# A change to a kernel

A Trainium2 kernel in raw Bass. Each change is traced through the code before it is run; then its result is given, and at the end why.

## The inputs

From the reference program:

~~~python
D_MODEL = 1024
BATCH = 1
SEQ = 256
DEPTH = 1
CHUNK = 64
Q_BLOCK = 128
N_MEM = 256
EPS = 1e-6
SB_HD = 128
SB_HEADS = D_MODEL // SB_HD
SB_W = SB_HEADS * SB_HD
ML_HEADS = 4
ML_HD = D_MODEL // ML_HEADS
ML_W = ML_HEADS * ML_HD
X_HEADS = 4
X_HD = D_MODEL // X_HEADS
X_W = X_HEADS * X_HD
CONV_W = 4
D_FF = 4 * D_MODEL
N_BRANCH = 3
IN_SIZES = (SB_W, SB_W, SB_W, ML_W, ML_W, ML_W, ML_W, ML_HEADS, ML_HEADS, X_W, N_BRANCH * D_MODEL)
IN_SPLITS = tuple(int(v) for v in np.cumsum(IN_SIZES)[:-1])
N_IN = int(sum(IN_SIZES))
HEAD_DIM = 64
N_ATT_HEADS = 12
ATT_WIDTH = N_ATT_HEADS * HEAD_DIM
DILATED_PATTERNS = ((128, 1), (512, 4), (2048, 16))
ATT_BLOCK = 128
SSM_EXPAND = 2
SSM_INNER = SSM_EXPAND * D_MODEL
SSM_HEAD_DIM = 64
SSM_HEADS = SSM_INNER // SSM_HEAD_DIM
SSM_GROUPS = 8
SSM_STATE = 128
SSM_CONV = 4
SSM_CHUNK = 128
CONV_DIM = SSM_INNER + 2 * SSM_GROUPS * SSM_STATE
FFN_HIDDEN = 4 * D_MODEL
N_BRANCHES = 2
IN_PROJ_WIDTH = sum(IN_SPLITS_2)
def setup_inputs(seed=0):
    out = dict(first_inputs(seed))
    for name, value in second_inputs(seed + 1).items():
        if name != "x":
            out[name + "_2"] = value
    return out
def setup_inputs(seed=0):
    import zlib
    import numpy as np
    out = dict(_drawn_inputs(seed))
    spreads = {}
    factors = {'g_mix': 3.634,
     'b_gate': 8.0,
     'conv_b': 64.0,
     'ml_norm_g': 40.872,
     'g_mem': 8.0,
     'q_norm_g': 8.0,
     'k_norm_g': 8.0,
     'g_mlp': 8.453,
     'b_gate_2': 200.0,
     'conv_b_2': 200.0,
     'norm_mix_pre_w_2': 8.0,
     'dt_bias_2': 3.97,
     'd_skip_2': 64.0,
     'ssm_norm_w_2': 64.0,
     'norm_mix_post_w_2': 64.0,
     'norm_ffn_pre_w_2': 64.0,
     'norm_ffn_post_w_2': 64.0,
     'a_log_2': 3.349}
    for name, (base, spread) in spreads.items():
        noise = np.random.default_rng([zlib.crc32(name.encode()), seed]).standard_normal(out[name].shape)
        drawn = base * np.exp(spread * noise) if base else spread * noise
        out[name] = jnp.asarray(drawn.astype(out[name].dtype))
    for name, factor in factors.items():
        out[name] = (out[name] * factor).astype(out[name].dtype)
    return out
~~~

## The kernel

This version passes the check below. Parts that the changes do not touch are left out, as marked.

~~~python
import concourse.bass as bass
from concourse import mybir
from contextlib import ExitStack
FP32 = mybir.dt.float32
FP32R = mybir.dt.float32r
ALU = mybir.AluOpType
ACT = mybir.ActivationFunctionType
AXX = mybir.AxisListType.X
P = 128
T = 256
D = 1024
KT = D // P
# ... lines 13 to 22 left out
    before = [sum(filled[v] for v in range(u % SLOTS, u, SLOTS)) for u in range(len(filled))]
# ... lines 24 to 35 left out
H0, M0, Y0 = 0, 8, 16
YSB, YML, YX = Y0, Y0 + 8, Y0 + 16
YAT, YSS = Y0, Y0 + 6
U0 = 8
SQ = 4400
# ... lines 41 to 64 left out
def build(nc, a, out):
    ctx = ExitStack()
    with ctx:
# ... lines 68 to 70 left out
        def S(name):
            if name not in sems:
                sems[name] = ctx.enter_context(nc.semaphore(name))
            return sems[name]
# ... lines 75 to 79 left out
        res = sb("res", [P, KT, T])
        mix = sb("mix", [P, KT, T])
        cst = sb("cst", [P, 3 * P + 2 * 384])
        ident, ones, later = (cst[:, n * P:(n + 1) * P] for n in range(3))
# ... lines 84 to 89 left out
        arena = sb("arena", [P, 7600])
        ps = ctx.enter_context(nc.psum_tensor("ps", [P, 8, 512], FP32))
        col = param_columns()
        def cells(at, *dims):
            n = 1
            for d in dims:
                n *= d
            v = arena[:, at:at + n]
            if len(dims) == 2:
                return v.rearrange("p (a b) -> p a b", a=dims[0])
            if len(dims) == 3:
                return v.rearrange("p (a b c) -> p a b c", a=dims[0], b=dims[1])
            return v
        def bank(b, *dims):
            v = ps[:, b, :]
            if len(dims) == 3:
                return v[:, 0:dims[0] * dims[1] * dims[2]].rearrange("p (a b c) -> p a b c", a=dims[0], b=dims[1])
            if len(dims) == 2:
                return v[:, 0:dims[0] * dims[1]].rearrange("p (a b) -> p a b", a=dims[0])
            return v[:, 0:dims[0]]
# ... lines 110 to 113 left out
        def need(eng, name, n):
            if n > 0:
                eng.wait_ge(S(name), n)
# ... lines 117 to 138 left out
        def split_hi(act, u):
            s, n = u % SLOTS, u // SLOTS
            act.wait_ge(S(f"w_in{s}"), n * 32 + (32 if s else 0))
            need(act, f"unit{s}", n)
# ... lines 143 to 148 left out
        def finished(eng, u):
            eng.wait_ge(S(f"unit{u % SLOTS}"), u // SLOTS + 1)
# ... lines 151 to 156 left out
        def products(pe, u, o, at, tok, nk=KT, out_=None, start=True, stop=True, lo=None):
            s = u % SLOTS
            dst = unit_bank(u)[:, o] if out_ is None else out_
            for k in range(nk):
# ... lines 161 to 163 left out
                for m, (wt, xt) in enumerate(((w_hi, x_hi), (w_hi, x_lo), (w_lo, x_hi))):
# ... lines 165 to 168 left out
                    last = nc.tensor.matmul(dst, l, r, start=start and k == 0 and m == 0,
                                            stop=stop and k == nk - 1 and m == 2)
            return last
        def thin_products(dst, c0, n, at):
            for k in range(KT):
                c = slice(k * 40 + c0, k * 40 + c0 + n)
                for m, (wt, xt) in enumerate(((thin_hi, x_hi), (thin_hi, x_lo), (thin_lo, x_hi))):
                    last = nc.tensor.matmul(dst, wt[:, c], xt[:, at + k, :], start=k == 0 and m == 0,
                                            stop=k == KT - 1 and m == 2)
            return last
        memt = cells(5120, KT, T)
        c_kq, c_v, c_sq, c_r, c_kqn, c_p, c_pT = (cells(0, 4, T), cells(1024, 2, T), cells(1536, 4, T), cells(2560, 2, T),
                                                  cells(3072, 4, T), cells(4096, 2, T), cells(4608, 2, T))
        g_out, g_arow, g_bsum, g_top, g_one = (cells(5120, 2, T)[0:4], *(cells(n, T)[0:4] for n in (5632, 5888, 6144, 6400)))
        g_lf, g_zf, g_zi = (cells(n, T)[0:4] for n in (6656, 6912, 7168))
        s_q, s_k, s_v, s_e, s_p, s_n, s_ls = (cells(0, 2, T), cells(512, 2, T), cells(1024, 2, T), cells(1536, 2, 384),
                                              cells(2304, 2, 384), cells(3072, 2, 384), cells(3840, 2, 384))
        m_qkp, m_cv, m_v, m_o = cells(4608, 4, 260), cells(5648, 4, T), cells(6672, 2, T), cells(0, 2, T)
        m_bc, m_w, m_sc, m_e, m_hm, m_sq, m_r = (cells(512, 2, T), cells(1024, 384), cells(1408, 384), cells(1792, T),
                                                 cells(2048, 2, T), cells(2560, 2, T), cells(3072, T))
        gt = cells(3344, 2, T)
        a_q, a_k, a_v, a_bias, a_p, a_pT = (cells(0, 2, T), cells(512, 2, T), cells(6144, 2, T), cells(1536, 4, 384),
# ... lines 191 to 197 stand in the diff
        def conv_tiles(i):
            return [2 * i, 2 * i + 1, 2 * i + 8, 2 * i + 9]
        def ssm_tiles(i):
            return [2 * i, 2 * i + 1, i + 16, i + 24]
        def U(stage, i, n=0, per=1):
            return BASE[stage] + per * i + n
# ... lines 204 to 208 left out
        def _(sp):
            def quarters(dst, src, name):
                for n in (0, 4):
                    sp.dma_start(dst[:, n:n + 4], src[:, n:n + 4]).then_inc(S(f"{name}{n}"), 16)
            def gated(stage, w, wp, gate):
                for i in range(4):
                    load(sp, U(stage, i, 0, 2), halves(w, 0, i * CW + gate))
                    load(sp, U(stage, i, 1, 2), halves(wp, 0, i * CW))
            def plain(stage, w, n):
                for i in range(n):
                    load(sp, U(stage, i), halves(w, 0, i * CW))
            def deep(stage, w):
                for i in range(16):
                    load(sp, U(stage, i), halves(w, i % 4 * KT, i // 4 * CW))
            quarters(memt, a["mem_t"], "mem_in")
            for i in range(4):
# ... lines 225 to 228 left out
                if i == 0:
                    load(sp, k, mem_k[::-1])
                    quarters(res[:, :, :], a["x_t"], "x_in")
# ... lines 232 to 243 left out
            gated("gx", w_in, a["w_x_proj"][0], GATE + 2 * D)
            gated("gs", w_in, a["w_sb_proj"][0], GATE)
            gated("gm", w_in, a["w_ml_proj"][0], GATE + D)
            plain("out", a["w_out"][0], 4)
            plain("up", a["w_ff1"][0], 16)
            deep("down", a["w_ff2"][0])
# ... lines 250 to 257 left out
            for i in range(4):
                load(sp, U("ga", i, 0, 2), halves(w_in2, 0, i * CW + GATE2))
                load(sp, U("ga", i, 1, 2), halves(a["w_att_proj_2"][0], 0, i * CW, 6))
# ... lines 261 to 264 left out
            plain("out2", a["w_out_2"][0], 4)
            plain("up2", a["w_up_2"][0], 16)
            deep("down2", a["w_down_2"][0])
            sp.wait_ge(S("y_ready"), 4)
            sp.dma_start(out[0].rearrange("(t p) d -> p t d", p=P), cells(0, 2, D)).then_inc(S("y_out"), 16)
            sp.wait_ge(S("y_out"), 16)
        @block.gpsimd
        def _(pool):
            nc.gpsimd.memset(eps, EPS).then_inc(S("eps"), 1)
            nc.gpsimd.memset(ones, 1.0).then_inc(S("ones"), 1)
# ... lines 275 to 278 left out
            for j in range(4):
                need(pool, "m_hm", j)
                pool.dma_start(m_bc, a["rows"][0:2, j:j + 1, :].rearrange("r h t -> (r h) t").partition_broadcast(P))\
                    .then_inc(S("m_bc"), 16)
            pool.wait_ge(S("dt_rows"), 1)
            pool.dma_start(a["rows"][2], t_acs).then_inc(S("dt_out"), 16)
            pool.wait_ge(S("dt_out"), 16)
# ... lines 286 to 292 stand in the diff
        @block.scalar
        def _(act):
            ahead = iter(range(len(FILLED)))
            chain = Chain(act, S("act_chain"))
            A = nc.scalar.activation
            def inv_rms(dst, src, n):
                chain(A(dst, src, ACT.Ln, bias=eps, scale=1.0 / n))
                return A(dst, dst, ACT.Exp, scale=-0.5)
            def tables():
                act.preload_act_table_set("natural_log_exp_and_others")
            def evac(u, dst, func=ACT.Copy):
                finished(act, u)
                A(dst, unit_bank(u), func).then_inc(taken(u), 1)
            def split():
                split_hi(act, next(ahead))
# ... lines 308 to 325 left out
            for b in range(4):
                v = slice(2 * b, 2 * b + 2)
                act.wait_ge(S(f"x_in{b // 2 * 4}"), 16)
                A(mix[:, v], res[:, v], ACT.Square).then_inc(S("x_sq"), 1)
            split()
            act.wait_ge(S("x_ss"), 1)
            inv_rms(cells(4096, T), bank(7, T), D).then_inc(S("x_rs"), 1)
            split()
            for b in range(4):
                act.wait_ge(S("x_n"), b + 1)
                A(rows(x_hi, H0 + 2 * b, 2), mix[:, 2 * b:2 * b + 2], ACT.Copy).then_inc(S("x_hi"), 1)
# ... lines 337 to 354 left out
            def cross(i, j):
                k, q, _ = cross_units(j)
                evacuated(act, k)
                evacuated(act, q)
                A(c_sq, c_kq, ACT.Square).then_inc(S("c_sq"), 1)
# ... lines 360 to 465 left out
            def mixed(i, n):
                act.wait_ge(S("p_used"), n + 2)
                A(rows(x_hi, 2 * i + M0, 2), rows(mix, 2 * i, 2), ACT.Copy).then_inc(S("mix_hi"), 1)
            def gated(stage, i, k, n, b_gate="b_gate"):
                split()
                gate(U(stage, i, 0, 2), 2 * i + k, n, b_gate)
                split()
# ... lines 473 to 488 left out
            def squares(src, at):
                A(rows(cells(SQ, KT, T), at, 2), rows(src, at, 2), ACT.Square).then_inc(S("n_sq"), 1)
# ... lines 491 to 505 left out
            def hidden(stage, c0):
                for c in range(16):
# ... lines 508 to 513 left out
                    A(rows(x_hi, 2 * c + U0, 2), cells(1024 + 512 * (c % 2), 2, T), ACT.Copy).then_inc(S("f_hi"), 1)
            def deep(dst, done0, stop):
                for b in range(16):
                    if b < stop:
                        split()
                    if b % 4 == 3:
                        act.wait_ge(S(f"deep{b // 4 % 2}"), b // 8 + done0 + 2)
                        squares(dst, b // 4 * 2)
            hidden("up", 0)
            deep(res, 0, 16)
            inverse(1)
            for b in range(4):
                act.wait_ge(S("n_t"), b + 1)
                high(cells(2048, KT, T), "norm_mix_pre_w_2", b)
            A(neg_a, a_log, ACT.Exp).then_inc(S("dt_a"), 1)
            A(thin_hi, tab[:, 0:40 * KT], ACT.Copy).then_inc(S("thin_hi"), 1)
            def step_sizes():
                act.wait_ge(S("dt_b"), 1)
                chain(A(t_sp, t_z, ACT.Abs))
                chain(A(t_sp, t_sp, ACT.Exp, scale=-1.0))
# ... lines 534 to 541 left out
            def att_turned(j):
                act.wait_ge(S("a_t"), j + 1)
                A(a_pT, ps[:, 3:7, 0:384], ACT.Copy).then_inc(S("a_pt"), 1)
            def att_out(j):
                act.wait_ge(S("a_y"), j + 1)
                A(rows(x_hi, 2 * j + YAT, 2), bank(7, 2, T), ACT.Copy).then_inc(S("a_hi"), 1)
# ... lines 548 to 560 left out
            def ssm_tap(i):
                evacuated(act, U("ssm", i, 0, 3))
                evacuated(act, U("ssm", i, 1, 3))
                need(act, "d_L", i)
                first_tap(d_xp, d_cv, "_2", ssm_tiles(i)).then_inc(S("d_c0"), 1)
# ... lines 566 to 574 stand in the diff
                                 bias=acs[:, s, 4 * j + h:4 * j + h + 1], scale=-1.0)
                last.then_inc(S("d_d"), 1)
            def ssm_decay(j):
                act.wait_ge(S("d_d"), j + 1)
                A(d_ec, d_ec, ACT.Exp, scale=-1.0).then_inc(S("d_e"), 1)
            def ssm_square(j):
                act.wait_ge(S("d_y"), j + 1)
                A(d_sq, d_y, ACT.Square).then_inc(S("d_sq"), 1)
            def ssm_norm(j):
                act.wait_ge(S("d_ss"), j + 1)
                inv_rms(d_r, bank(6, T), T).then_inc(S("d_r"), 1)
            def ssm_out(j):
                act.wait_ge(S("d_yn"), j + 1)
                A(rows(x_hi, 2 * j + YSS, 2), d_y, ACT.Copy).then_inc(S("d_hi"), 1)
            att_exps(2)
            split()
            act.wait_ge(S("m_pad"), 2)
# ... lines 592 to 601 stand in the diff
            split()
# ... lines 603 to 617 stand in the diff
            gated("ga", 1, 0, 13, "b_gate_2")
            ssm_square(7)
            gated("ga", 2, 0, 14, "b_gate_2")
            tables()
            ssm_norm(7)
            ssm_out(7)
            gated("ga", 3, 0, 15, "b_gate_2")
            for i in range(4):
                gate(U("gq", i, 0, 3), 2 * i + 8, 16 + i, "b_gate_2")
                for _ in range(3):
# ... lines 628 to 630 left out
            for b in range(4):
                if b < 3:
                    split()
                evacuated(act, U("out2", b))
                squares(mix, 2 * b)
            inverse(2)
            for b in range(4):
                act.wait_ge(S("r_post"), b + 1)
                high(res, "norm_ffn_pre_w_2", b)
                squares(res, 2 * b)
# ... lines 641 to 643 left out
            deep(mix, 2, 14)
            inverse(4)
            for b in range(2):
                act.wait_ge(S("end_t"), 2 * b + 2)
                A(cells(0, 2, D)[:, 1, 512 * b:512 * b + 512], bank(5 + b, 512), ACT.Copy).then_inc(S("y_ready"), 1)
        @block.vector
        def _(dve):
            ahead = iter(range(len(FILLED)))
            chain = Chain(dve, S("dve_chain"))
            V = nc.vector
            tt, ts, stt = V.tensor_tensor, V.tensor_scalar, V.scalar_tensor_tensor
            def split():
                split_lo(dve, next(ahead))
            def evac(u, dst):
                finished(dve, u)
                V.tensor_copy(dst, unit_bank(u)).then_inc(taken(u), 1)
# ... lines 660 to 662 left out
            def low(at, src, hi_name, n, lo_name, k=2):
                dve.wait_ge(S(hi_name), n)
                tt(rows(x_lo, at, k), src, rows(x_hi, at, k).bitcast(FP32), ALU.subtract).then_inc(S(lo_name), 1)
            for n, name in enumerate(("p_used", "q_proj", "deep0", "deep1")):
                V.memset(small[:, 200 + n:201 + n], 0.0).then_inc(S(name), 1)
            for b in range(4):
                v = slice(2 * b, 2 * b + 2)
                dve.wait_ge(S(f"mem_in{b // 2 * 4}"), 16)
                tt(cells(2048, KT, T)[:, v], memt[:, v], memt[:, v], ALU.mult).then_inc(S("mem_sq"), 1)
# ... lines 672 to 678 left out
            for n in (0, 4):
                dve.wait_ge(S("w_hi0_half" if n == 0 else "w_hi0"), 1)
                tt(w_lo[:, 0, n:n + 4], raw[:, 0, n:n + 4], w_hi[:, 0, n:n + 4].bitcast(FP32), ALU.subtract)\
                    .then_inc(S("w_lo0_half" if n == 0 else "w_split0"), 1)
            next(ahead)
            for b in range(4):
                dve.wait_ge(S("x_sq"), b + 1)
                tt(mix[:, 2 * b], mix[:, 2 * b], mix[:, 2 * b + 1], ALU.add).then_inc(S("x_pair"), 1)
            def cross_k(i):
# ... lines 688 to 691 left out
                tt(c_kq[:, 0:2], unit_bank(u), bc(mem_row, 2), ALU.mult).then_inc(taken(u), 1)
# ... lines 693 to 697 left out
            for b in range(4):
                for k in (2 * b, 2 * b + 1):
                    last = stt(mix[:, k], res[:, k], pc("g_mix", k), cells(4096, T), ALU.mult, ALU.mult)
                last.then_inc(S("x_n"), 1)
            split()
            for b in range(4):
                low(H0 + 2 * b, mix[:, 2 * b:2 * b + 2], "x_hi", b + 1, "x_lo")
            dve.wait_ge(S("tab"), 16)
            dve.wait_ge(S("thin_hi"), 1)
            tt(thin_lo, tab[:, 0:40 * KT], thin_hi.bitcast(FP32), ALU.subtract).then_inc(S("thin_lo"), 1)
# ... lines 708 to 710 left out
            def gate_inputs():
                dve.wait_ge(S("g_z"), 1)
                ts(g_zi, bank(7, 2, T)[0:4, 0], b_i, None, ALU.add)
                ts(g_zf, bank(7, 2, T)[0:4, 1], b_f, None, ALU.add).then_inc(S("g_b"), 1)
                dve.wait_ge(S("g_b"), 1)
            def gate_rows():
                chain(V.memset(g_one, 1.0))
                dve.wait_ge(S("g_sp"), 1)
                chain(stt(g_lf, g_zf, 0.0, g_lf, ALU.min, ALU.subtract))
                chain(V.tensor_tensor_scan(g_bsum, g_one, g_lf, 0.0, ALU.mult, ALU.add))
                chain(tt(g_arow, g_zi, g_bsum, ALU.subtract))
                chain(V.tensor_tensor_scan(g_top, g_arow, g_arow, 0.0, ALU.max, ALU.max))
# ... lines 723 to 728 stand in the diff
                    g = pc(("k_norm_g", "q_norm_g")[n // 2], n % 2)
                    last = stt(c_kqn[:, n], c_kq[:, n], g, c_r[:, n // 2], ALU.mult, ALU.mult)
                last.then_inc(S("c_n"), 1)
                dve.wait_ge(S("c_n"), j + 1)
                if i < 4:
# ... lines 734 to 739 left out
                chain(V.tensor_reduce(cx[:, 4:6], bank(4, 2, T), AXX, ALU.max, negate=True))
# ... lines 741 to 744 left out
                chain(V.reciprocal(cx[:, 6:8], cx[:, 2:4]))
# ... lines 746 to 762 left out
            def stick_rest(j):
                z = ps[:, 3:5, 0:384]
                dve.wait_ge(S("s_abs"), j + 1)
                chain(ts(s_n, z, P ** -0.5, 0.0, ALU.mult, ALU.max))
                dve.wait_ge(S("s_sp"), j + 1)
                chain(tt(s_n, s_n, s_p, ALU.add))
                chain(stt(s_ls, z, P ** -0.5, s_n, ALU.mult, ALU.subtract))
                tt(diagonals(s_n, 2), diagonals(s_n, 2), bc(diagonals(strict3, 1), 2), ALU.mult).then_inc(S("s_nm"), 1)
            def stick_later(j):
                dve.wait_ge(S("s_lt"), j + 1)
                tt(s_ls, s_ls, ps[:, 5:7, 0:384], ALU.subtract).then_inc(S("s_la"), 1)
                dve.wait_ge(S("s_A"), j + 1)
                tt(diagonals(s_p, 2), diagonals(s_p, 2), bc(diagonals(strict3, 1), 2), ALU.mult).then_inc(S("s_Am"), 1)
# ... lines 776 to 784 left out
            def conv(pad, dst, name, tiles, stride):
                for m in range(1, 4):
                    if m > 1:
                        chain(last)
                    for n in range(4):
                        last = stt(dst[:, n], pad[:, n, m:m + T], pc("conv_w" + name, tiles[n] + stride * m),
                                   dst[:, n], ALU.mult, ALU.add)
# ... lines 792 to 795 left out
            def mlstm_weights(j):
                dve.wait_ge(S("m_bc"), 16 * j + 16)
                for s, (lo, hi, at) in enumerate(((0, T, 0), (P, T, T))):
                    last = ts(m_w[:, at:at + hi - lo], m_bc[:, 0, lo:hi], acol[:, s, j:j + 1], 0.0, ALU.add, ALU.min)
                last.then_inc(S("m_w0"), 1)
                dve.wait_ge(S("m_w"), j + 1)
                chain(tt(diagonals(m_w, 1), diagonals(m_w, 1), diagonals(incl3, 1), ALU.mult))
# ... lines 803 to 805 left out
            def mlstm_divide(j):
                dve.wait_ge(S("m_den"), j + 1)
                dve.wait_ge(S("m_e"), j + 1)
                chain(stt(m_r, bank(4, T), -1.0, m_e, ALU.mult, ALU.max))
                chain(tt(m_r, m_r, bank(4, T), ALU.max))
                chain(V.reciprocal(m_r, m_r))
                dve.wait_ge(S("m_num"), j + 1)
                tt(m_hm, bank(5, 2, T), bc(m_r, 2), ALU.mult).then_inc(S("m_hm"), 1)
            def mlstm_scale(j):
# ... lines 815 to 817 left out
                chain(last)
            def mlstm_gate(j):
                dve.wait_ge(S("m_o"), j + 1)
                tt(m_hm, m_hm, m_o, ALU.mult).then_inc(S("m_y"), 1)
# ... lines 822 to 833 left out
            for i in range(1, 4):
# ... lines 835 to 838 left out
                split()
                split()
                mlstm_divide(i - 1)
                mlstm_conv(i)
# ... lines 843 to 851 stand in the diff
                finished(dve, u)
                tt(gt, gt, unit_bank(u), ALU.mult).then_inc(taken(u), 1)
                evacuated(dve, u)
                if first:
                    V.tensor_copy(dst, gt).then_inc(S("p_used"), 1)
                else:
                    tt(dst, dst, gt, ALU.add).then_inc(S("p_used"), 1)
                if n is not None:
                    low(2 * i + M0, dst, "mix_hi", n, "mix_lo")
            mlstm_weights(3)
            gated("gx", 0, True)
            mlstm_scores(3)
            gated("gx", 1, True)
            mlstm_divide(3)
            gated("gx", 2, True)
            mlstm_scale(3)
            mlstm_gate(3)
            gated("gx", 3, True)
            for i in range(4):
                gated("gs", i, False)
            for i in range(4):
                gated("gm", i, False, i + 1)
            def lower(src, g, b, splits):
                for k in (2 * b, 2 * b + 1):
# ... lines 876 to 882 stand in the diff
                        split()
                    finished(dve, u)
                    d = dst[:, 2 * b:2 * b + 2]
                    last = tt(d, d, unit_bank(u), ALU.add) if add else V.tensor_copy(d, unit_bank(u))
# ... lines 887 to 892 stand in the diff
                v = slice(2 * b, 2 * b + 2)
                tt(cells(2048, KT, T)[:, v], src[:, v], bc(rs_row(), 2), ALU.mult).then_inc(S("n_t"), 1)
            def added(g, b, before):
                dve.wait_ge(S("n_t"), before + b + 1)
# ... lines 897 to 903 stand in the diff
                    u = U(stage, c)
                    f, q = cells(512 * (c % 2), 2, T), cells(1024 + 512 * (c % 2), 2, T)
                    evacuated(dve, u)
                    chain(tt(q, f, bc(rs_row(), 2), ALU.mult))
# ... lines 908 to 914 stand in the diff
                    if b % 4 == 3:
                        c = b // 4
                        finished(dve, U(stage, b))
# ... lines 918 to 926 stand in the diff
                if b < 3:
                    scaled(1, res, b + 1)
                lower(nt, "norm_mix_pre_w_2", b, 1)
            chain(V.memset(t_one, 1.0))
            dve.wait_ge(S("dt_a"), 1)
            chain(ts(neg_a, neg_a, -1.0, None, ALU.mult))
            dve.wait_ge(S("thin_hi"), 2)
            tt(thin_lo, tab[:, 0:40 * KT], thin_hi.bitcast(FP32), ALU.subtract).then_inc(S("thin_lo"), 1)
            def step_sizes():
                dve.wait_ge(S("dt_z"), 1)
                ts(t_z, bank(4, T)[0:32], dtb, None, ALU.add).then_inc(S("dt_b"), 1)
                dve.wait_ge(S("dt_b"), 1)
                dve.wait_ge(S("dt_sp"), 1)
                chain(stt(t_dt, t_z, 0.0, t_sp, ALU.max, ALU.add))
                chain(ts(t_la, t_dt, neg_a, None, ALU.mult))
                V.tensor_tensor_scan(t_acs, t_one, t_la, 0.0, ALU.mult, ALU.add).then_inc(S("dt_rows"), 1)
# ... lines 943 to 946 left out
            def att_logits(j):
                dve.wait_ge(S("a_bias"), 16 * j + 16)
                dve.wait_ge(S("a_l"), j + 1)
                stt(a_p, ps[:, 3:7, 0:384], 0.125, a_bias, ALU.mult, ALU.add).then_inc(S("a_b"), 1)
# ... lines 951 to 953 left out
            def att_weights(j):
                dve.wait_ge(S("a_p"), j + 1)
                chain(V.reciprocal(ax[:, 16:24], ax[:, 8:16]))
                for t, v in enumerate((slice(0, P), slice(P, 384))):
                    r = bc(ax[:, 16 + 4 * t:20 + 4 * t], v.stop - v.start, 2)
                    last = tt(a_p[:, :, v], a_p[:, :, v], r, ALU.mult)
                last.then_inc(S("a_pn"), 1)
            def att_low(j):
                low(2 * j + YAT, bank(7, 2, T), "a_hi", j + 1, "a_lo")
# ... lines 963 to 978 left out
            def ssm_inputs(j):
                dve.wait_ge(S("d_cb"), j + 1)
                tt(d_cb, bank(3, 384), incl3, ALU.mult)
                for t in range(2):
# ... lines 983 to 989 stand in the diff
                need(dve, "d_lo", j)
                for c in range(2):
                    last = ts(d_y[:, c], d_cv[:, c], skip[:, 2 * j + c:2 * j + c + 1], None, ALU.mult)
                last.then_inc(S("d_s"), 1)
            def ssm_gate(j):
                dve.wait_ge(S("d_yp"), j + 1)
                dve.wait_ge(S("d_s"), j + 1)
                chain(tt(d_y, d_y, bank(5, 2, T), ALU.add))
                evacuated(dve, U("ssm", j, 2, 3))
                tt(d_y, d_y, d_z, ALU.mult).then_inc(S("d_y"), 1)
            def ssm_conv(i):
                dve.wait_ge(S("d_c0"), i + 1)
                conv(d_xp, d_cv, "_2", ssm_tiles(i), 32).then_inc(S("d_cv"), 1)
            def ssm_scale(j):
                dve.wait_ge(S("d_r"), j + 1)
                for c in range(2):
                    last = stt(d_y[:, c], d_y[:, c], pc("ssm_norm_w_2", 2 * j + c), d_r, ALU.mult, ALU.mult)
                last.then_inc(S("d_yn"), 1)
            def ssm_low(j):
                low(2 * j + YSS, d_y, "d_hi", j + 1, "d_lo")
            att_logits(2)
            split()
            V.memset(d_xp[:, :, 0:3], 0.0).then_inc(S("m_pad"), 1)
# ... lines 1013 to 1038 stand in the diff
            ssm_scale(7)
            ssm_low(7)
            gated("ga", 3, True)
            for i in range(4):
                for _ in range(3):
                    split()
                evacuated(dve, U("gq", i, 0, 3))
                finished(dve, U("gq", i, 2, 3))
                tt(gt, gt, ps[:, 3:5, 0:T], ALU.mult).then_inc(S("q_proj"), 1)
                dve.wait_ge(S("q_proj"), i + 2)
# ... lines 1049 to 1055 stand in the diff
                    scaled(2, mix, b + 1)
# ... lines 1057 to 1067 stand in the diff
                    scaled(4, mix, b + 1)
                added("norm_ffn_post_w_2", b, 8).then_inc(S("end"), 1)
            for b in range(2):
                dve.wait_ge(S("end_t"), 2 * b + 1)
                V.tensor_copy(cells(0, 2, D)[:, 0, 512 * b:512 * b + 512], bank(3 + b, 512)).then_inc(S("y_ready"), 1)
        @block.tensor
        def _(pe):
            FP, TOK = False, True
            def mm(o, l, r, start=True, stop=True):
                return nc.tensor.matmul(o, l, r, start=start, stop=stop)
            def tr(o, i):
                return nc.tensor.transpose(o, i, ident[0:i.shape[0], 0:i.shape[0]])
            def begin(u):
                need(pe, f"bank{u % SLOTS}", BANKED[u])
                pe.wait_ge(S(f"w_split{u % SLOTS}"), u // SLOTS + 1)
            def half(u, o, at, tok=FP, nk=KT, lo=None):
                if o == 0:
                    begin(u)
                last = products(pe, u, o, at, tok, nk, lo=lo)
                if o == 1:
                    last.then_inc(S(f"unit{u % SLOTS}"), 1)
            def unit(u, at, tok=FP, nk=KT, lo=None):
                half(u, 0, at, tok, nk, lo)
                half(u, 1, at, tok, nk)
            def first_unit():
                for o in range(2):
                    dst = unit_bank(0)[:, o]
                    cols = slice(o * P, (o + 1) * P)
                    for k in range(KT):
                        pe.wait_ge(S("mem_hi"), k // 2 + 1)
                        pe.wait_ge(S("w_hi0" if k // 4 else "w_hi0_half"), 1)
                        nc.tensor.matmul(dst, w_hi[:, 0, k, cols], x_hi[:, M0 + k, :], start=k == 0, stop=False)
                    for k in range(KT):
                        pe.wait_ge(S("mem_lo"), k // 2 + 1)
                        nc.tensor.matmul(dst, w_hi[:, 0, k, cols], x_lo[:, M0 + k, :], start=False, stop=False)
                    for k in range(KT):
                        pe.wait_ge(S("w_split0" if k // 4 else "w_lo0_half"), 1)
                        last = nc.tensor.matmul(dst, w_lo[:, 0, k, cols], x_hi[:, M0 + k, :],
                                                start=False, stop=k == KT - 1)
                last.then_inc(S("unit0"), 1)
            pe.wait_ge(S("ones"), 1)
            for b in range(4):
                pe.wait_ge(S("mem_sq"), b + 1)
                for k in (2 * b, 2 * b + 1):
                    last = mm(bank(6, T), ones, cells(2048, KT, T)[:, k], k == 0, k == KT - 1)
            last.then_inc(S("mem_ss"), 1)
            first_unit()
            for b in range(4):
                pe.wait_ge(S("x_pair"), b + 1)
                last = mm(bank(7, T), ones, mix[:, 2 * b], b == 0, b == 3)
# ... lines 1118 to 1127 left out
                    last = thin_products(bank(7, 2, T)[0:4, part], 4 * part, 4, H0)
                last.then_inc(S("g_z"), 1)
            def gate_columns():
                pe.wait_ge(S("g_rows"), 1)
                for t in range(2):
# ... lines 1133 to 1141 stand in the diff
                for t in range(2):
                    for d in range(2):
                        last = mm(bank(4, 2, T)[:, t], c_kqn[:, 2 + d, t * P:(t + 1) * P], c_kqn[:, d], d == 0, d == 1)
                last.then_inc(S("c_lg"), 1)
            def cross_turn(j):
# ... lines 1147 to 1151 left out
            def cross_values(j):
                pe.wait_ge(S("c_pt"), j + 1)
                evacuated(pe, cross_units(j)[2])
                for d in range(2):
                    for m in range(2):
                        last = mm(bank(6, 2, T)[:, d], c_v[:, m, d * P:(d + 1) * P], c_pT[:, m], m == 0, m == 1)
                last.then_inc(S("c_y"), 1)
            _, q, v = cross_units(0)
            unit(v, M0, TOK)
            unit(q, H0, FP, lo=("x_lo", 0, 2))
            for i in range(1, 5):
                k, q, v = (U("cross", i, n, 3) for n in range(3))
                mem = M0 if i < 4 else H0
                half(k, 0, mem)
# ... lines 1166 to 1168 left out
                half(k, 1, mem)
                half(q, 0, H0)
                cross_logits(i - 1)
                half(q, 1, H0)
                half(v, 0, mem, TOK)
                cross_turn(i - 1)
                half(v, 1, mem, TOK)
# ... lines 1176 to 1178 left out
            def stick_logits(j):
                evacuated(pe, U("stick", j, 0, 3))
                evacuated(pe, U("stick", j, 1, 3))
                for h in range(2):
                    mm(bank(3 + h, 384)[:, 0:T], s_k[:, h, 0:P], s_q[:, h, :])
                    last = mm(bank(3 + h, 384)[:, T:384], s_k[:, h, P:T], s_q[:, h, P:T])
                last.then_inc(S("s_z"), 1)
            def stick_sums(j):
                pe.wait_ge(S("s_nm"), j + 1)
                for h in range(2):
                    mm(bank(5 + h, 384)[:, 0:T], later, s_n[:, h, 0:T], True, False)
                    mm(bank(5 + h, 384)[:, P:T], ones, s_n[:, h, T:384], False, True)
                    last = mm(bank(5 + h, 384)[:, T:384], later, s_n[:, h, T:384])
# ... lines 1192 to 1208 left out
            def mlstm_scores(j):
# ... lines 1210 to 1212 left out
                for d in range(2):
                    last = mm(bank(3, 384)[:, T:384], m_cv[:, 2 + d, P:T], m_cv[:, d, P:T], d == 0, d == 1)
                last.then_inc(S("m_s"), 1)
            def mlstm_values(j):
                pe.wait_ge(S("m_sc"), j + 1)
                evacuated(pe, U("mlstm", j, 2, 4))
                mm(bank(4, T), ones, m_sc[:, 0:T], True, False)
                mm(bank(4, T)[:, P:T], ones, m_sc[:, T:384], False, True).then_inc(S("m_den"), 1)
                for d in range(2):
                    mm(bank(5, 2, T)[:, d], m_v[:, 0, d * P:(d + 1) * P], m_sc[:, 0:T], True, False)
                    last = mm(bank(5, 2, T)[:, d, P:T], m_v[:, 1, d * P:(d + 1) * P], m_sc[:, T:384], False, True)
                last.then_inc(S("m_num"), 1)
            def mlstm_sums(j):
                pe.wait_ge(S("m_sq"), j + 1)
                for d in range(2):
                    last = mm(bank(6, T), ones, m_sq[:, d], d == 0, d == 1)
                last.then_inc(S("m_ss"), 1)
            q, k, v, o = (U("mlstm", 0, n, 4) for n in range(4))
            half(q, 0, H0)
            stick_logits(3)
            half(q, 1, H0)
            unit(k, H0)
            stick_sums(3)
            unit(v, H0, TOK)
            stick_values(3)
            unit(o, H0)
            for i in range(1, 4):
                q, k, v, o = (U("mlstm", i, n, 4) for n in range(4))
                unit(q, H0)
                mlstm_scores(i - 1)
                unit(k, H0)
                half(v, 0, H0, TOK)
                mlstm_values(i - 1)
                half(v, 1, H0, TOK)
                half(o, 0, H0)
                mlstm_sums(i - 1)
                half(o, 1, H0)
            def gated(stage, i, at, nk=KT):
                unit(U(stage, i, 0, 2), H0)
                unit(U(stage, i, 1, 2), at, FP, nk)
            pe.wait_ge(S("c_lo"), 4)
            gated("gx", 0, YX)
            mlstm_scores(3)
            gated("gx", 1, YX)
            mlstm_values(3)
            gated("gx", 2, YX)
            mlstm_sums(3)
            gated("gx", 3, YX)
            pe.wait_ge(S("s_lo"), 4)
            for i in range(4):
                gated("gs", i, YSB)
            pe.wait_ge(S("m_lo"), 4)
# ... lines 1265 to 1273 stand in the diff
                for b in range(16):
                    u, c = U(stage, b), b // 4
                    begin(u)
                    pe.wait_ge(S("f_lo"), 8 * done0 + 4 * (b % 4 + 1))
                    if b % 4 == 0:
                        pe.wait_ge(S(f"deep{c % 2}"), c // 2 + done0 + 1)
                    for o in range(2):
                        last = products(pe, u, o, U0 + KT * (b % 4), FP, out_=bank(3 + c % 2 * 2 + o, T),
                                        start=b % 4 == 0, stop=b % 4 == 3)
                    last.then_inc(S(f"unit{u % SLOTS}"), 1)
            unit(U("out", 0), M0, lo=("mix_lo", 0, 2))
            unit(U("out", 1), M0)
            norm(0, 0)
            unit(U("out", 2), M0)
            norm(0, 1)
            unit(U("out", 3), M0)
            half(U("up", 0), 0, H0, lo=("n_lo", 0, 1))
            norm(0, 2)
            half(U("up", 0), 1, H0)
            norm(0, 3)
            for i in range(1, 16):
                unit(U("up", i), H0)
            deep("down", 0)
# ... lines 1297 to 1309 left out
            def att_logits(j):
# ... lines 1311 to 1314 left out
                for h in range(4):
                    o, c = head(h)
                    mm(bank(3 + h, 384)[:, 0:P], a_q[o, c, 0:P], a_k[o, c, 0:P])
                    last = mm(bank(3 + h, 384)[:, P:384], a_q[o, c, P:T], a_k[o, c, :])
                last.then_inc(S("a_l"), 1)
            def att_turn(j):
# ... lines 1321 to 1324 left out
                last.then_inc(S("a_t"), 1)
            def att_values(j):
                pe.wait_ge(S("a_pt"), j + 1)
                evacuated(pe, U("att", j, 2, 3))
                for h in range(4):
                    o, c = head(h)
                    mm(bank(7, 2, T)[o, c], a_v[:, 0, 64 * h:64 * h + 64], a_pT[:, h, 0:T], True, False)
                    last = mm(bank(7, 2, T)[o, c, P:T], a_v[:, 1, 64 * h:64 * h + 64], a_pT[:, h, T:384], False, True)
                last.then_inc(S("a_y"), 1)
            q, k, v = (U("att", 0, n, 3) for n in range(3))
            unit(q, H0, lo=("n_lo", KT, 1))
            step_sizes()
            unit(k, H0)
            half(v, 0, H0, TOK)
            step_columns()
            half(v, 1, H0, TOK)
            for i in (1, 2):
                q, k, v = (U("att", i, n, 3) for n in range(3))
                att_logits(i - 1)
                unit(q, H0)
                unit(k, H0)
                half(v, 0, H0, TOK)
                att_turn(i - 1)
                half(v, 1, H0, TOK)
                att_values(i - 1)
            def ssm_scores(j):
                pe.wait_ge(S("d_xc"), j + 1)
                mm(bank(3, 384)[:, 0:T], d_cv[:, 2, 0:P], d_cv[:, 3, :])
                mm(bank(3, 384)[:, T:384], d_cv[:, 2, P:T], d_cv[:, 3, P:T])
# ... lines 1354 to 1356 left out
                last.then_inc(S("d_cb"), 1)
            def ssm_values(j):
                pe.wait_ge(S("d_L"), j + 1)
                for h in range(4):
                    o, c = head(h)
                    mm(bank(5, 2, T)[o, c], d_xd[:, 0, 64 * h:64 * h + 64], d_ec[:, h, 0:T], True, False)
                    last = mm(bank(5, 2, T)[o, c, P:T], d_xd[:, 1, 64 * h:64 * h + 64], d_ec[:, h, T:384], False, True)
                last.then_inc(S("d_yp"), 1)
            def ssm_sums(j):
                pe.wait_ge(S("d_sq"), j + 1)
                for c in range(2):
                    last = mm(bank(6, T), ones, d_sq[:, c], c == 0, c == 1)
                last.then_inc(S("d_ss"), 1)
            x, b_c, z = (U("ssm", 0, n, 3) for n in range(3))
            att_logits(2)
            unit(x, H0)
            unit(b_c, H0)
            half(z, 0, H0)
            att_turn(2)
            half(z, 1, H0)
            att_values(2)
            for i in range(1, 8):
# ... lines 1379 to 1391 stand in the diff
            ssm_sums(7)
            gated("ga", 3, YAT, 6)
            pe.wait_ge(S("d_lo"), 8)
            for i in range(4):
                unit(U("gq", i, 0, 3), H0)
                pe.wait_ge(S("q_proj"), i + 1)
                for kb in range(2):
                    u = U("gq", i, 1 + kb, 3)
                    begin(u)
                    for o in range(2):
                        last = products(pe, u, o, YSS + KT * kb, FP, out_=bank(3 + o, T), start=kb == 0, stop=kb == 1)
                    last.then_inc(S(f"unit{u % SLOTS}"), 1)
            unit(U("out2", 0), M0, lo=("mix_lo", 4, 2))
            for b in range(1, 4):
                unit(U("out2", b), M0)
                norm(2, b - 1)
            norm(2, 3)
            half(U("up2", 0), 0, H0, lo=("n_lo", 2 * KT, 1))
            for b in range(2):
                norm(3, b)
            half(U("up2", 0), 1, H0)
            for b in range(2, 4):
                norm(3, b)
            for i in range(1, 16):
                unit(U("up2", i), H0)
            deep("down2", 2)
            for b in range(4):
                norm(4, b)
            for b in range(2):
                pe.wait_ge(S("end"), 2 * b + 2)
                for t in range(2):
                    for k in range(4):
                        last = tr(bank(3 + 2 * t + b, 4, P)[:, k], res[:, 4 * b + k, t * P:(t + 1) * P])
                    last.then_inc(S("end_t"), 1)
INPUTS = ("x", "mem", "g_mix", "w_in", "b_if", "b_gate", "conv_w", "conv_b", "ml_norm_g", "g_mem", "w_mem_kv",
          "q_norm_g", "k_norm_g", "w_sb_proj", "w_ml_proj", "w_x_proj", "w_out", "g_mlp", "w_ff1", "w_ff2",
# ... lines 1428 to 1430 left out
def constants():
    import numpy as np
    p, f = np.arange(P)[:, None], np.arange(P)[None, :]
    one = np.ones((P, P))
    table = np.concatenate([p == f, one, p > f, f > p, one, f > p, f >= p, one, f >= p], 1)
    first = [2.0 ** (-(i + 1)) for i in range(8)]
    slopes = np.array(first + [2.0 ** (-0.5 * (i + 1)) for i in range(0, 8, 2)], np.float32)
# ... lines 1438 to 1483 left out
~~~

## The check

Each version is built for the chip and then run in the instruction-level simulator with its race detector on. The run must end, and the outputs must be finite and agree with the reference within bounds. A version can fail by a data race, a semaphore race, a deadlock, NaN or inf, wrong values, a read of memory that it has not written, or a refusal by the build. The simulator fills memory that was never written with NaN and refuses most reads of bytes that still belong to an earlier tile.

## Change 1, to the kernel above

~~~diff
--- before.py
+++ after.py
@@ -191,7 +191,7 @@
                                             cells(3072, 4, 384), cells(4608, 4, 384))
         t_acs, t_dt, t_z, t_la, t_sp, t_one = (mix[0:32, n] for n in range(6))
         d_xp, d_cv, d_z = cells(0, 4, 260), cells(1040, 4, T), cells(2064, 2, T)
-        d_ab, d_cb, d_xd, d_ec, d_sq, d_r, d_y = (cells(3600, 4, T), cells(4624, 384), cells(5008, 2, T), cells(5520, 4, 384),
+        d_ab, d_cb, d_xd, d_ec, d_sq, d_r, d_y = (cells(3584, 4, T), cells(4624, 384), cells(5008, 2, T), cells(5520, 4, 384),
                                                   cells(2576, 2, T), cells(3088, T), cells(7056, 2, T))
         def rs_row():
             return cells(4096, T)
@@ -286,7 +286,7 @@
             for j in range(3):
                 need(pool, "a_b", j)
                 pool.dma_start(a_bias, a["att_bias"][:, 4 * j:4 * j + 4, :]).then_inc(S("a_bias"), 16)
-            pool.wait_ge(S("a_lo"), 3)
+            pool.wait_ge(S("a_t"), 3)
             for j in range(8):
                 need(pool, "d_d", j)
                 pool.dma_start(d_ab, a["rows"][2, 4 * j:4 * j + 4, :].partition_broadcast(P)).then_inc(S("d_bc"), 16)
@@ -566,9 +566,11 @@
             def ssm_silu(i):
                 act.wait_ge(S("d_cv"), i + 1)
                 A(d_cv, d_cv, ACT.Silu).then_inc(S("d_xc"), 1)
+            def ssm_z(i):
                 evac(U("ssm", i, 2, 3), d_z, ACT.Silu)
             def ssm_exponents(j):
                 act.wait_ge(S("d_bc"), 16 * j + 16)
+                need(act, "d_yp", j)
                 for h in range(4):
                     for s, (lo, hi, at) in enumerate(((0, T, 0), (P, T, T))):
                         last = A(d_ec[:, h, at:at + hi - lo], d_ab[:, h, lo:hi], ACT.Relu,
@@ -592,10 +594,11 @@
             evac(U("ssm", 0, 0, 3), d_xp[:, 0:2, 3:259])
             split()
             att_turned(2)
-            split()
             ssm_tap(0)
+            split()
             att_out(2)
             ssm_silu(0)
+            ssm_z(0)
             ssm_exponents(0)
             tables()
             ssm_decay(0)
@@ -603,15 +606,16 @@
             for i in range(1, 8):
                 evac(U("ssm", i, 0, 3), d_xp[:, 0:2, 3:259])
                 split()
-                split()
                 ssm_tap(i)
-                ssm_square(i - 1)
+                split()
                 ssm_exponents(i)
                 ssm_silu(i)
+                ssm_square(i - 1)
+                ssm_z(i)
                 tables()
+                ssm_decay(i)
+                split()
                 ssm_norm(i - 1)
-                ssm_decay(i)
-                split()
                 ssm_out(i - 1)
             gate(U("ga", 0, 0, 2), 0, 12, "b_gate_2")
             split()
@@ -723,6 +727,8 @@
                 ts(g_out[:, 0], g_top, -1.0, None, ALU.mult)
                 stt(g_out[:, 1], g_bsum, -1.0, g_top, ALU.mult, ALU.subtract).then_inc(S("g_rows"), 1)
             def cross(i, j):
+                dve.wait_ge(S("c_sq"), j + 1)
+                tt(c_sq[:, 0:4:2], c_sq[:, 0:4:2], c_sq[:, 1:4:2], ALU.add).then_inc(S("c_pair"), 1)
                 split()
                 dve.wait_ge(S("c_r"), j + 1)
                 for n in range(4):
@@ -843,9 +849,9 @@
                 mlstm_scale(i - 1)
                 split()
                 mlstm_gate(i - 1)
-            def gated(stage, i, first, n=None):
-                split()
-                split()
+            def gated(stage, i, first, n=None, splits=2):
+                for _ in range(splits):
+                    split()
                 u = U(stage, i, 1, 2)
                 dst = rows(mix, 2 * i, 2)
                 evacuated(dve, u - 1)
@@ -876,7 +882,11 @@
                     dve.wait_ge(S("n_hi"), KT * splits + k + 1)
                     stt(x_lo[:, H0 + k], src[:, k], pc(g, k), x_hi[:, H0 + k].bitcast(FP32),
                         ALU.mult, ALU.subtract).then_inc(S("n_lo"), 1)
-            def four(stage, dst, add, g=None):
+            def pair(n, b):
+                sq = cells(SQ, KT, T)
+                dve.wait_ge(S("n_sq"), 4 * n + b + 1)
+                tt(sq[:, 2 * b], sq[:, 2 * b], sq[:, 2 * b + 1], ALU.add).then_inc(S("n_pair"), 1)
+            def four(stage, dst, add, n, g=None):
                 for b in range(4):
                     u = U(stage, b)
                     if b < 3:
@@ -887,6 +897,7 @@
                     last.then_inc(taken(u), 1)
                     if g is not None:
                         lower(dst, g, b, 0)
+                    pair(n, b)
             def scaled(n, src, b):
                 if b == 0:
                     dve.wait_ge(S("n_r"), n + 1)
@@ -897,7 +908,7 @@
                 for k in (2 * b, 2 * b + 1):
                     last = stt(res[:, k], cells(2048, KT, T)[:, k], pc(g, k), res[:, k], ALU.mult, ALU.add)
                 return last
-            four("out", res, True, "g_mlp")
+            four("out", res, True, 0, "g_mlp")
             split()
             def hidden(stage, c0):
                 for c in range(16):
@@ -908,7 +919,7 @@
                     tt(q, q, f, ALU.mult).then_inc(S("f_sq"), 1)
                     split()
                     low(2 * c + U0, q, "f_hi", c + c0 + 1, "f_lo")
-            def deep(stage, dst, add, stop):
+            def deep(stage, dst, add, n, stop):
                 for b in range(16):
                     if b < stop:
                         split()
@@ -918,9 +929,10 @@
                         d, v = rows(dst, 2 * c, 2), ps[:, 3 + c % 2 * 2:5 + c % 2 * 2, 0:T]
                         last = tt(d, d, v, ALU.add) if add else V.tensor_copy(d, v)
                         last.then_inc(S(f"deep{c % 2}"), 1)
+                        pair(n, c)
             dve.wait_ge(S("n_r"), 1)
             hidden("up", 0)
-            deep("down", res, True, 16)
+            deep("down", res, True, 1, 16)
             nt = cells(2048, KT, T)
             scaled(1, res, 0)
             for b in range(4):
@@ -983,7 +995,9 @@
                     last = tt(d_xd[:, t].rearrange("p (h c) -> p h c", h=4),
                               bank(4, 2, T)[:, t].rearrange("p (h c) -> p h c", h=4),
                               bc(dtc[:, t, 4 * j:4 * j + 4], 64, 2), ALU.mult)
-                chain(last)
+                last.then_inc(S("d_in"), 1)
+            def ssm_mask(j):
+                dve.wait_ge(S("d_in"), j + 1)
                 dve.wait_ge(S("d_e"), j + 1)
                 tt(d_ec, d_ec, bc(d_cb, 4), ALU.mult).then_inc(S("d_L"), 1)
             def ssm_skip(j):
@@ -1013,26 +1027,30 @@
             att_weights(2)
             split()
             evac(U("ssm", 0, 1, 3), d_xp[:, 2:4, 3:259])
+            ssm_conv(0)
             split()
             att_low(2)
-            ssm_conv(0)
             for i in range(1, 8):
                 ssm_inputs(i - 1)
+                ssm_mask(i - 1)
                 split()
                 if i > 1:
                     ssm_scale(i - 2)
                     ssm_low(i - 2)
                 ssm_skip(i - 1)
-                split()
                 evac(U("ssm", i, 1, 3), d_xp[:, 2:4, 3:259])
+                split()
+                ssm_conv(i)
+                split()
                 ssm_gate(i - 1)
-                ssm_conv(i)
-                split()
+            ssm_inputs(7)
+            ssm_mask(7)
+            split()
             ssm_scale(6)
             ssm_low(6)
-            gated("ga", 0, True)
-            ssm_inputs(7)
             ssm_skip(7)
+            split()
+            gated("ga", 0, True, splits=0)
             gated("ga", 1, True)
             ssm_gate(7)
             gated("ga", 2, True)
@@ -1049,7 +1067,7 @@
                 dst = rows(mix, 2 * i, 2)
                 tt(dst, dst, gt, ALU.add).then_inc(S("p_used"), 1)
                 low(2 * i + M0, dst, "mix_hi", i + 5, "mix_lo")
-            four("out2", mix, False)
+            four("out2", mix, False, 2)
             scaled(2, mix, 0)
             for b in range(4):
                 if b < 3:
@@ -1057,11 +1075,13 @@
                 added("norm_mix_post_w_2", b, 4).then_inc(S("r_post"), 1)
                 if b > 0:
                     lower(res, "norm_ffn_pre_w_2", b - 1, 2)
+                    pair(3, b - 1)
             lower(res, "norm_ffn_pre_w_2", 3, 2)
+            pair(3, 3)
             split()
             dve.wait_ge(S("n_r"), 4)
             hidden("up2", 16)
-            deep("down2", mix, False, 14)
+            deep("down2", mix, False, 4, 14)
             scaled(4, mix, 0)
             for b in range(4):
                 if b < 3:
@@ -1133,9 +1153,9 @@
                     last = tr(bank(7, 2, 4)[:, t], g_arow[:, t * P:(t + 1) * P])
                 last.then_inc(S("g_ct"), 1)
             def cross_sums(j):
-                pe.wait_ge(S("c_sq"), j + 1)
-                for n in range(4):
-                    last = mm(bank(3, 2, T)[:, n // 2], ones, c_sq[:, n], n % 2 == 0, n % 2 == 1)
+                pe.wait_ge(S("c_pair"), j + 1)
+                for n in range(2):
+                    last = mm(bank(3, 2, T)[:, n], ones, c_sq[:, 2 * n])
                 last.then_inc(S("c_ss"), 1)
             def cross_logits(j):
                 pe.wait_ge(S("c_n"), j + 1)
@@ -1265,9 +1285,8 @@
             for i in range(4):
                 gated("gm", i, YML)
             def norm(n, b):
-                pe.wait_ge(S("n_sq"), 4 * n + b + 1)
-                for k in (2 * b, 2 * b + 1):
-                    last = mm(bank(7, T), ones, cells(SQ, KT, T)[:, k], k == 0, k == KT - 1)
+                pe.wait_ge(S("n_pair"), 4 * n + b + 1)
+                last = mm(bank(7, T), ones, cells(SQ, KT, T)[:, 2 * b], b == 0, b == 3)
                 if b == 3:
                     last.then_inc(S("n_ss"), 1)
             def deep(stage, done0):
@@ -1379,13 +1398,19 @@
                 x, b_c, z = (U("ssm", i, n, 3) for n in range(3))
                 unit(x, H0)
                 ssm_scores(i - 1)
-                unit(b_c, H0)
+                half(b_c, 0, H0)
+                if i > 1:
+                    ssm_sums(i - 2)
+                half(b_c, 1, H0)
                 ssm_values(i - 1)
                 unit(z, H0)
-                ssm_sums(i - 1)
             pe.wait_ge(S("a_lo"), 3)
-            gated("ga", 0, YAT, 6)
+            x, b_c = (U("ga", 0, n, 2) for n in range(2))
+            unit(x, H0)
             ssm_scores(7)
+            half(b_c, 0, YAT, FP, 6)
+            ssm_sums(6)
+            half(b_c, 1, YAT, FP, 6)
             gated("ga", 1, YAT, 6)
             ssm_values(7)
             gated("ga", 2, YAT, 6)
~~~

### Trace

1. Hunks in order.
- `d_ab` moves from cell 3600 to 3584.
- Pool's wait before the `d_ab` loads becomes `a_t` ≥ 3 instead of `a_lo` ≥ 3.
- ACT splits `ssm_z` out of `ssm_silu`; `ssm_exponents` gains `need(act, "d_yp", j)`; the SSM prologue and loop are reordered.
- DVE `cross` gains a pair add on `c_sq`, semaphore `c_pair`.
- DVE `gated` takes `splits`.
- New `pair` on the SQ cells with `n_pair`, called in `four`, in `deep` and after `lower`; signatures gain `n`.
- `ssm_inputs` is split by `d_in` into `ssm_mask`; the DVE SSM loop and tail are reordered.
- PE: `cross_sums` and `norm` use half the matmuls; `ssm_sums` moves one trip later.

2. Memory of `d_ab`. `cells(3584, 4, T)` is 3584 to 4608. `a_p` is 3072 to 4608 and `a_pT` is 4608 to 6144, so the new range ends exactly where `a_pT` begins. Old 3600 reached 4624, into `a_pT`, which explains the earlier `a_lo` wait. Can the DMA overwrite a live `a_p`? Its last reader is PE's `att_turn(2)`, and `last.then_inc(S("a_t"), 1)` gives the third count. Matmuls complete in order (the Trainium skill, TensorE page), so `a_t` ≥ 3 covers every transpose, and the DVE writes of `a_p` precede them. `d_cb` at 4624 is untouched. `gt`, 3344 to 3856, overlaps `d_ab`, but ACT's `gate` of "ga" comes after `ssm_decay(7)`, whose wait `d_d` ≥ 8 covers `ssm_exponents(7)`, which waited for the last load and was its last reader.

3. Split counting. Working back from the final `deep`, with stop 14, the DVE splits in SSM trip i are for ssm(i,2), ssm(i+1,0), ssm(i+1,1). ACT's three are (i+1,0), (i+1,1), (i+1,2). Trip 7 on DVE ends with ga(0,1); the two added splits in the tail are ga(1,0) and ga(1,1), and `splits=0` in `gated("ga", 0, ...)` removes exactly two. Totals agree. The definition of SLOTS is left out; use of banks 0 to 2 for units suggests three.

4. Prologue, i = 0. ACT: evac x, split (1,0), `att_turned(2)`, `ssm_tap(0)`, split (1,1), `att_out(2)`. The tap writes `d_cv`, 1040 to 2064, over part of `a_bias`; `a_t` ≥ 3 implies the logits were consumed. The tap waits for DVE's evac of b_c(0), which is before `ssm_conv(0)`. DVE then waits `d_c0`, which ACT reaches after `a_t`; PE needs only the z(0) split for that, DVE's first one there. Split (1,1) needs unit b_c(0), which PE finishes before `att_turn(2)`. `att_low(2)` then meets `a_hi`. No cycle. `exponents(0)` writes `d_ec` over `a_pT` and `a_v`, after `att_out(2)` waited `a_y`.

5. Middle trip, i = 3, for deadlock. PE: x(3) has its DVE split from trip 2; `ssm_scores(2)` needs `silu(2)`; half b_c(3); `ssm_sums(1)` needs `d_sq` ≥ 2, from ACT `ssm_square(1)` in trip 2, which needs DVE `gate(1)` at the end of DVE trip 2. `gate(1)` needs `values(1)` from PE trip 2. Met.
ACT trip 2 ends with `ssm_norm(1)`, needing `d_ss` ≥ 2 from PE trip 3. Before it, ACT has already issued `silu(2)`, splits (3,0), (3,1), (3,2) and `decay(2)`, all that PE and DVE need. `ssm_out(1)` waits for `ssm_scale(1)` in DVE trip 3, after `inputs(2)`, `mask(2)` and split (3,2). All are available. No cycle.

6. Same trip for ACT 3: `exponents(3)` waits `d_yp` ≥ 3, that is `values(2)`, the last reader of `d_ec`. `silu(3)` waits `conv(3)`, which needs tap(3) and split (4,0), both earlier on ACT. `square(2)` waits `gate(2)`, behind split (4,1), also issued. `z(3)` follows `square(2)`, so `gate(2)` has read `d_z`. Square overwrites `d_sq`: `norm(1)` in trip 2 waited `d_ss`, so `sums(1)` has read it.

7. Is `d_cv` safe from tap(3)? Readers are `ssm_scores(2)` with the unseen transposes, and `ssm_skip(2)`. `need(act, "d_L", i)` covers the PE reads through `d_cb`. The skip precedes `evac(U("ssm", i, 1, 3), ...)` on DVE, a FIFO queue, and the tap waits for that evac. Covered.

8. `d_y`, bank 5, bank 6, `d_xd`. `skip(2)` follows `low(1)`, which waited `d_hi`, so ACT's reads are done. `values(3)` writes bank 5 only after `mask(3)`, which DVE issues after `gate(2)`. `sums(2)` writes bank 6 after `square(2)`, which ACT issues after `norm(1)` read it. `inputs(3)` writes `d_xd` after `d_cb` ≥ 4, which PE posts after `values(2)`. `mask` waits `d_in`, whose increment sits on the last input write, after the `d_cb` product on the same queue.

9. Tail. PE: ga(0,0), `scores(7)`, half ga(0,1), `sums(6)`, other half, then ga 1, `values(7)`. DVE `inputs(7)` and `mask(7)` need `silu(7)` and `decay(7)`, issued. Split ga(1,0) has its high half from ACT's third split in trip 7, before `norm(6)`. `scale(6)` needs `norm(6)`, hence `sums(6)`, which has `d_sq` = 7. Split ga(1,1) needs ACT's split after gate(ga 0), which follows `out(6)`, met by `scale(6)`. `gate(7)` needs `d_yp` = 8, and its PE splits are issued. Closed by hand without a cycle.

10. `pair`. Calls use n = 0, 1, 2, 3, 4, four each, in DVE order, giving 20 increments; `norm` waits 4n+b+1. Each waits `n_sq` for ACT's square of the same pair. In `four("out2")` ACT's `squares(mix, 2 * b)` follows only `evacuated`, posted by DVE before the pair. In `deep`, DVE posts `deep{c % 2}` before `pair`. For n = 3 DVE runs `lower` then `pair(3, b-1)`; ACT runs `high` then `squares`, fed by `r_post` already posted. PE's first up2 half needs all `n_lo`, none behind `norm(3, ·)`. Reuse of SQ for n+1 follows `inverse(n)`, hence PE's reads. The sum is row 2b plus row 2b+1; bank 7 accumulates with start at b == 0 and stop at b == 3. Values are unchanged.

11. `c_pair`. `c_sq[:, 0:4:2]` and `c_sq[:, 1:4:2]` are both [P, 2, 256]; PE then reads rows 0 and 2 into the two halves of bank 3. The second start clears bits only, not the first half's data. Could the new DVE wait before `split()` block? ACT's `cross` begins with `evacuated` of units of trip j and then the Square. The lines of the cross loop between are left out; nothing printed makes that Square depend on the deferred split.

12. ACT tables. Relu stands in every set, by the Trainium skill's ScalarE page; `tables()` precedes the Exp and Ln work. Signatures of `four` and `deep` match their calls.

13. Weighing: no fault was found. The riskiest new access is Pool's earlier `d_ab` write, closed by `pool.wait_ge(S("a_t"), 3)` with the end at cell 4608. The residual doubt is the unseen cross loop. A pass is forecast.

Verdict before the run: it passes the check (chance of passing: 88 in 100).

### Result

The version passed the check. It also gave the right result on a Trainium2 chip.

## Why change 1 passed

A near version failed with a data race:

~~~text
RaceCondition: Single-core race (core 0)
READ(arena) without proper synchronization with prior op WRITE(arena) which is Activation instruction #419, but this READ is only synchronized with Activation instructions through #409.
Prior Instruction I-1557 : ACT Activation wait:S[unit0]>=39 out=[dt.float32@arena_set+2064:[[7600, 128], [1, 512]]] in=[dt.float32@ps_set:[[4096, 128], [1, 512]], 0, 1, 0] func=ActivationFunctionType.Silu  update:S[bank0]++1
[cut]
~~~

From that version to this one:

~~~diff
--- before.py
+++ after.py
@@ -611,6 +611,6 @@
                 ssm_exponents(i)
                 ssm_silu(i)
+                ssm_square(i - 1)
                 ssm_z(i)
-                ssm_square(i - 1)
                 tables()
                 ssm_decay(i)
~~~

The fragile place is the buffer `d_z` at cell 2064. Each trip ACT refills it with `evac(U("ssm", i, 2, 3), d_z, ACT.Silu)`, while DVE's `ssm_gate(i - 1)` still has to read the previous contents in `tt(d_y, d_y, d_z, ALU.mult).then_inc(S("d_y"), 1)`. The waits inside `evac` concern the unit's PSUM result, and no printed wait there concerns that read. The order comes from `ssm_square(i - 1)` standing before `ssm_z(i)`: it runs `act.wait_ge(S("d_y"), j + 1)`, so ACT cannot reach the refill until the read is counted.

The near version differs only in having these two calls swapped. Its message names I-1557, an ACT `Silu` writing 512 cells at `arena_set+2064`, as Activation instruction #419, and a READ synchronized only through #409. The write is therefore an `ssm_z` refill. The reader is not printed; it is likely `ssm_gate` of the previous trip.

The deciding rule, that a write and a read of the same cells need an ordering wait, comes from the message. The kernel before the change kept it too: `ssm_square(i - 1)` stood before `ssm_silu(i)`, which then held the evacuation. This version also ran right on the chip; no chip run of the near version is shown.

The trace in hindsight. Step 6 decided it: "`z(3)` follows `square(2)`, so `gate(2)` has read `d_z`". Step 13 ranked the `d_ab` load as riskiest; the near version broke on `d_z`.

One detail is false. Step 10 says "ACT's `squares(mix, 2 * b)` follows only `evacuated`"; for b below 3 a `split()` also precedes it. DVE's matching split comes before `pair` too, so the conclusion stands. The same step's "Values are unchanged" holds only up to fp32 rounding, since each pair is now added before the matmul.

Step 3 rested on a guessed SLOTS, step 7 on unseen transposes, and step 11 on the left-out cross loop. The pass settles the cross-loop doubt for the simulator, and the right result on the chip adds that run.

To carry over. When reordering calls on one engine, find for each write to a single-buffered tile the wait that proves another engine's last read is done, and check that it still precedes the write, even when that wait sits inside a neighbouring call with another purpose.
